# A change to a kernel

A Trainium2 kernel in Tile. Each change is traced through the code before it is run; then its result is given, and at the end why.

## The inputs

From the reference program:

~~~python
D_MODEL = 1024
BATCH = 1
SEQ = 512
DEPTH = 2
GRID_W = 64
CTX_LEN = 256
HEAD_DIM = 64
N_HEADS = D_MODEL // HEAD_DIM
HEADS_A = N_HEADS // 2
HEADS_B = N_HEADS - HEADS_A
GQA_GROUP = 4
KV_A = HEADS_A // GQA_GROUP
KV_B = HEADS_B // GQA_GROUP
WINDOW = 128
Q_BLOCK = 128
HEADS_C = D_MODEL // (2 * HEAD_DIM)
FFN_HIDDEN = ((8 * D_MODEL // 3 + 255) // 256) * 256
ROPE_THETA = 10000.0
EPS = 1e-6
NEG_INF = -1e30
N_EVEN = (DEPTH + 1) // 2
N_ODD = DEPTH // 2
EVEN_IN = (HEADS_A + 2 * KV_A + HEADS_B + 2 * KV_B) * HEAD_DIM
EVEN_OUT = (HEADS_A + HEADS_B) * HEAD_DIM
ODD_IN = 3 * 2 * HEADS_C * HEAD_DIM
ODD_OUT = HEADS_C * 2 * HEAD_DIM
kernel_name = "hybrid_dit_window_axial_diff_prefix"
_drawn_inputs = setup_inputs
def setup_inputs(seed: int = 0) -> dict:
    key = jax.random.key(seed)
    ks = jax.random.split(key, 26)
    f32 = jnp.float32
    def nrm(k, shape, s):
        return jax.random.normal(k, shape, f32) * s
    def gain(k, shape):
        return 1.0 + 0.02 * jax.random.normal(k, shape, f32)
    D, F, d = D_MODEL, FFN_HIDDEN, HEAD_DIM
    return {
        "x": nrm(ks[0], (BATCH, SEQ, D), 1.0),
        "c": nrm(ks[1], (BATCH, D), 1.0),
        "ctx": nrm(ks[2], (BATCH, CTX_LEN, D), 1.0),
        "c_ctx": nrm(ks[3], (D,), 1.0),
        "mod_w": nrm(ks[4], (DEPTH, D, 6 * D), 0.5 * D ** -0.5),
        "mod_b": nrm(ks[5], (DEPTH, 6 * D), 0.02),
        "norm_mix_w": gain(ks[6], (DEPTH, D)),
        "norm_ffn_w": gain(ks[7], (DEPTH, D)),
        "ev_w_in": nrm(ks[8], (N_EVEN, D, EVEN_IN), D ** -0.5),
        "ev_w_out": nrm(ks[9], (N_EVEN, EVEN_OUT, D), EVEN_OUT ** -0.5),
        "ev_qn_a": gain(ks[10], (N_EVEN, d)),
        "ev_kn_a": gain(ks[11], (N_EVEN, d)),
        "ev_qn_b": gain(ks[12], (N_EVEN, d)),
        "ev_kn_b": gain(ks[13], (N_EVEN, d)),
        "ev_sink_a": nrm(ks[14], (N_EVEN, HEADS_A), 0.5),
        "od_w_in": nrm(ks[15], (N_ODD, D, ODD_IN), D ** -0.5),
        "od_w_out": nrm(ks[16], (N_ODD, ODD_OUT, D), ODD_OUT ** -0.5),
        "od_qn": gain(ks[17], (N_ODD, d)),
        "od_kn": gain(ks[18], (N_ODD, d)),
        "od_lq1": nrm(ks[19], (N_ODD, d), 0.1),
        "od_lk1": nrm(ks[20], (N_ODD, d), 0.1),
        "od_lq2": nrm(ks[21], (N_ODD, d), 0.1),
        "od_lk2": nrm(ks[22], (N_ODD, d), 0.1),
        "od_subln": gain(ks[23], (N_ODD, 2 * d)),
        "ffn_w_in": nrm(ks[24], (DEPTH, D, 2 * F), D ** -0.5),
        "ffn_w_out": nrm(ks[25], (DEPTH, F, D), F ** -0.5),
    }
def setup_inputs(seed=0):
    import zlib
    import numpy as np
    out = dict(_drawn_inputs(seed))
    spreads = {}
    factors = {'norm_mix_w': 8.0,
     'norm_ffn_w': 6.625,
     'ev_qn_a': 8.0,
     'ev_kn_a': 8.0,
     'ev_qn_b': 8.0,
     'ev_kn_b': 8.0,
     'ev_sink_a': 8.0,
     'od_qn': 8.0,
     'od_kn': 8.0,
     'od_lq1': 8.0,
     'od_lk1': 8.0,
     'od_lq2': 37.516,
     'od_lk2': 8.0,
     'od_subln': 197.35}
    for name, (base, spread) in spreads.items():
        noise = np.random.default_rng([zlib.crc32(name.encode()), seed]).standard_normal(out[name].shape)
        drawn = base * np.exp(spread * noise) if base else spread * noise
        out[name] = __import__('jax').numpy.asarray(drawn.astype(out[name].dtype))
    for name, factor in factors.items():
        out[name] = (out[name] * factor).astype(out[name].dtype)
    return out
~~~

## The kernel

This version passes the check below. Parts that the changes do not touch are left out, as marked.

~~~python
import math
from contextlib import ExitStack, contextmanager
from itertools import islice
import numpy as np
import concourse.bass as bass
import concourse.tile as tile
from concourse import mybir
from concourse._compat import with_exitstack
F32 = mybir.dt.float32
F32R = mybir.dt.float32r
BF16 = mybir.dt.bfloat16
AF = mybir.ActivationFunctionType
# ... lines 13 to 15 left out
P = 128
D = 1024
KT = D // P
# ... lines 19 to 23 left out
HD = 64
# ... lines 25 to 47 left out
def backbone(es: ExitStack, tc: tile.TileContext, x, c, ctx, c_ctx, mod_w, mod_b, norm_mix_w, norm_ffn_w,
# ... lines 49 to 54 left out
    keep = es.enter_context(tc.tile_pool(name="keep", bufs=1))
# ... lines 56 to 69 left out
        return keep.tile(shape, F32, name=name, tag="raw", bufs=2)
    def acc_tile(name, n=512, one=None):
        if one is None:
# ... lines 73 to 76 left out
    def tr_tile(name, shape, dt=F32, one=None):
        if one is None:
# ... lines 79 to 130 left out
    def mod_steps(l, part, n, new_tile, pool, bank, wide=None, room=("modr", 1)):
        width, pieces = 256, 2
        c0 = part * D + n * width
        ps = p_1.tile([P, width], F32, name="mod", tag=bank) if wide is None else \
# ... lines 135 to 157 left out
    def mod_stream(groups, pool, bank):
# ... lines 159 to 161 left out
        def bank_tile(name, shape):
            one = bank()
            return tr_tile(name, shape) if one is None else p_1.tile(shape, F32, name=name, tag=one)
# ... lines 165 to 214 left out
                for _ in rows.pop():
                    pass
            if full:
                rows.append(sums(full.pop()))
                next(rows[0])
            if len(raws) == 2 or not pieces and raws:
                with behind("evac"):
                    products(*raws.pop(0))
            if pieces:
                load(*pieces.pop(0))
            yield
    def add_mod(l, part, k0, k1, ps, streams):
        mc = modc[l][:, part, k0:k1, 0:streams]
        nc.vector.tensor_tensor(mc, ps, bc(bcol[:, l, part, k0:k1], 2, streams), ALU.add)
        if part in (1, 4):
            f = 0 if part == 1 else 1
            w0 = 16 + 16 * f + 8 * l
            nc.vector.scalar_tensor_tensor(aff[l][:, f, k0:k1, 0:streams], mc, 1.0,
                                           bc(cols[:, w0 + k0:w0 + k1], 2, streams), ALU.add, ALU.mult)
    gmem = {}
    def gate_mem(l, part, i, bank=None):
        ps = tr_tile("gps", [KT, P]) if bank is None else p_1.tile([KT, P], F32, name="gps", tag=bank)
        nc.tensor.transpose(ps, modc[l][:, part, :, i], ident)
        row = small.tile([KT, P], F32, name="grow", tag="grow", bufs=2)
        nc.vector.tensor_copy(row, ps)
        mem = gmem[l, part, i] = dram.tile([KT, P], F32, name="gmem", tag=f"gmem{l}{part}{i}")
        nc.sync.dma_start(mem, row)
    def gate_row(l, part, i, pool):
        if (l, part, i) not in gmem:
            gate_mem(l, part, i)
        g = pool.tile([P, D], F32, name=f"g{i}", tag=f"g{i}")
        with tc.issue_after(turn["load"].ins):
            nc.sync.dma_start(g, dram_rows(gmem[l, part, i].rearrange("k p -> (k p)")))
        return g
    hT = [[keep.tile([P, KT, SEQ], F32R, name=f"hT{j}", tag=f"hT{j}"), None] for j in range(2)]
    def ctx_room(shape, dtype, name):
        return [keep.tile(shape, dtype, name=f"{name}{j}", tag=f"hTc{j}") for j in range(2)]
    def open_ctx():
        for j, new in enumerate(ctx_room([P, KT, TOK - SEQ], F32R, "hTc")):
            hT[j][1] = new
    open_ctx()
    def cols_T(j, s0, s1):
        return hT[j][0][:, :, s0:s1] if s1 <= SEQ else hT[j][1][:, :, s0 - SEQ:s1 - SEQ]
    def tile_T(j, t):
        return cols_T(j, t * P, (t + 1) * P)
    def norm_steps(t, xt, l, f, pool, tags=(("nh", 2), ("nhc", 2)), room=None, bank=tr_tile, to=None, pool_scale=False):
        i = 0 if t < NTX else 1
        h, hc = room or (pool.tile([P, KT, P], F32, name=name, tag=tag, bufs=n)
                         for name, (tag, n) in zip(("nh", "nhc"), tags))
        halves = hc if isinstance(hc, list) else [hc[:, 0:4], hc[:, 4:8]]
        ss = small.tile([P, 1], F32, name="nss", tag="nss")
        xt = xt.rearrange("p (k c) -> p k c", c=P)
        turn["square"] = nc.scalar.activation(h, xt, AF.Square, accum_out=ss)
        r = rsqrt(ss, 1, 1.0 / D, "n")
        if pool_scale:
            turn["pool_scale"] = nc.gpsimd.tensor_scalar(h, xt, r, 1.0, ALU.mult, ALU.mult)
        else:
            turn[f"scaled{t}"] = nc.scalar.activation(h, xt, AF.Copy, scale=r)
        yield
        for g in range(2):
            pt = bank("npt", [P, 4, P])
            for k in range(4):
                turn["npt"] = nc.tensor.transpose(pt[:, k, :], h[:, 4 * g + k, :], ident)
            ks = slice(4 * g, 4 * g + 4)
            for k in range(4):
                kk = 4 * g + k
                sc, sh = aff[l][:, f, kk, i:i + 1], modc[l][:, 3 * f, kk, i:i + 1]
                if g:
                    nc.scalar.activation(halves[g][:, k], pt[:, k, :], AF.Identity, bias=sh, scale=sc)
                else:
                    nc.vector.tensor_scalar(halves[g][:, k], pt[:, k, :], sc, sh, ALU.mult, ALU.add)
            hi, lo = (to(j, g) if to else tile_T(j, t)[:, ks] for j in range(2))
            turn["hi"] = nc.scalar.copy(hi, halves[g])
            (nc.gpsimd if g and not pool_scale else nc.vector).tensor_sub(lo, halves[g], f32(hi))
    def norm_hT(*args, **kw):
        with tc.high_priority(300):
            for _ in norm_steps(*args, **kw):
                pass
    def unit(pool, views, shape, bufs, name, sub=None, new_tile=raw_tile):
        raw = new_tile(shape, name + "r")
# ... lines 295 to 300 stand in the diff
            nc.scalar.copy(hi, raw)
            (sub or nc.vector).tensor_sub(lo, raw, f32(hi))
        return hi, lo
    def load_x(t, back=False):
        xt = keep.tile([P, D], F32, name=f"x{t}", tag="xo", bufs=6)
        src, t0 = (out if back else x, t) if t < NTX else (ctx, t - NTX)
        nc.sync.dma_start(xt, src[0, t0 * P:(t0 + 1) * P, :])
        return xt
    def rope_tables(pool, wq, wk):
        rp = raw_tile([P, NTX, 2, HD], "rp")
        nc.sync.dma_start(rp, rope)
        w = pool.tile([P, 2, HD], F32, name="rw", tag="rw")
        nc.sync.dma_start(w[:, 0, :], dram_rows(wq))
        nc.sync.dma_start(w[:, 1, :], dram_rows(wk))
        nc.vector.tensor_scalar(w[:, 0, :], w[:, 0, :], HD ** -0.5, None, ALU.mult)
        tb = pool.tile([P, 2, NTX, 2, HD], F32, name="rt", tag="rt")
        for j in range(2):
            nc.vector.tensor_tensor(tb[:, j, :, 0, :], rp[:, :, 0, :], bc(w[:, j, :], 1, NTX), ALU.mult)
            sw = swap_pairs(w[:, j, :])
            nc.vector.tensor_tensor(tb[:, j, :, 1, :].rearrange("p t (a b) -> p t a b", b=2),
                                    rp[:, :, 1, :].rearrange("p t (a b) -> p t a b", b=2),
                                    bc(sw, 1, NTX), ALU.mult)
        return w, tb
    def head_tables(pool, wq, wk, nq, nk):
        rp = raw_tile([P, NTX, 2, HD], "rp")
        nc.sync.dma_start(rp, rope)
        n = nq + nk
        w = pool.tile([P, 2, 2, HD], F32, name="rw", tag="rw")
        nc.sync.dma_start(w[:, 0, 0, :], dram_rows(wq))
        nc.sync.dma_start(w[:, 0, 1, :], dram_rows(wk))
        nc.vector.tensor_scalar(w[:, 0, 0, :], w[:, 0, 0, :], HD ** -0.5, None, ALU.mult)
        for j in range(2):
            nc.vector.tensor_copy(w[:, 1, j, :].rearrange("p (a b) -> p a b", b=2), swap_pairs(w[:, 0, j, :]))
        tb = pool.tile([P, NTX, 2, n, HD], F32, name="rt", tag="rt")
        wc = pool.tile([P, n, HD], F32, name="rc", tag="rc")
        for j, h0, m in ((0, 0, nq), (1, nq, nk)):
            nc.vector.tensor_copy(wc[:, h0:h0 + m], bc(w[:, 0, j, :], 1, m))
            for i in range(2):
                wj = bc(bc(w[:, i, j, :], 1, m), 1, NTX)
                nc.vector.tensor_tensor(tb[:, :, i, h0:h0 + m], bc(rp[:, :, i, :], 2, m), wj, ALU.mult)
        return wc, tb
    def rotate_all(raw, h0, n, t, wc, tb, pool):
        sq = pool.tile([P, n * HD], F32, name="sq", tag="qz", bufs=2)
        nc.scalar.activation(sq, raw, AF.Square)
        ss = small.tile([P, n], F32, name="qss", tag="qss")
        nc.vector.tensor_reduce(ss, sq.rearrange("p (h d) -> p h d", d=HD), AX.X, ALU.add)
        r = rsqrt(ss, n, 1.0 / HD, "q")
        y = pool.tile([P, n, HD], F32, name="qy", tag="qy", bufs=2)
        rh = raw.rearrange("p (h d) -> p h d", d=HD)
        if t >= NTX:
            nc.vector.tensor_tensor(y, rh, wc[:, h0:h0 + n], ALU.mult)
            return y, r
        z = pool.tile([P, n, HD], F32, name="qz", tag="qz", bufs=2)
        nc.vector.tensor_tensor(z.rearrange("p h (a b) -> p (h a) b", b=2),
                                swap_pairs(raw), tb[:, t, 1].rearrange("p h (a b) -> p (h a) b", b=2), ALU.mult)
        nc.vector.tensor_tensor(y, rh, tb[:, t, 0], ALU.mult)
        nc.vector.tensor_add(y, y, z)
        return y, r
    def rotate(raw, nq, nk, t, w, tb, pool):
        n = nq + nk
        sq = pool.tile([P, n * HD], F32, name="sq", tag="qz", bufs=2)
        nc.scalar.activation(sq, raw, AF.Square)
        ss = small.tile([P, n], F32, name="qss", tag="qss")
        nc.vector.tensor_reduce(ss, sq.rearrange("p (h d) -> p h d", d=HD), AX.X, ALU.add)
        r = rsqrt(ss, n, 1.0 / HD, "q")
        y = pool.tile([P, n, HD], F32, name="qy", tag="qy", bufs=2)
        rh = raw.rearrange("p (h d) -> p h d", d=HD)
        parts = [p for p in ((0, 0, nq), (1, nq, nk)) if p[2]]
        if t >= NTX:
            for j, h0, m in parts:
                nc.vector.tensor_tensor(y[:, h0:h0 + m], rh[:, h0:h0 + m], bc(w[:, j, :], 1, m), ALU.mult)
            return y, r
        z = pool.tile([P, n, HD], F32, name="qz", tag="qz", bufs=2)
        for j, h0, m in parts:
            sn = tb[:, j, t, 1, :].rearrange("p (a b) -> p a b", b=2)
            nc.vector.tensor_tensor(z[:, h0:h0 + m].rearrange("p h (a b) -> p h a b", b=2),
                                    swap_pairs(rh[:, h0:h0 + m]), bc(sn, 1, m), ALU.mult)
            nc.vector.tensor_tensor(y[:, h0:h0 + m], rh[:, h0:h0 + m], bc(tb[:, j, t, 0, :], 1, m), ALU.mult)
        nc.vector.tensor_add(y, y, z)
        return y, r
# ... lines 381 to 386 left out
    def residual(xt, ps, g, n, pool=None, eng=nc.vector, rb=2):
        tmp = ps if pool is None else pool.tile([P, 512], F32, name="rtmp", tag="rtmp", bufs=rb)
# ... lines 389 to 395 left out
    def weights0(b, wp, subs, new_tile=raw_tile, loads=((0, 1), (), (2,), (3,))):
        qc, kc, vc = ((b * 256, 512 + 64 * b, 640 + 64 * b) if b < 2 else
                      (768 + (b - 2) * 256, 1280 + 64 * (b - 2), 1408 + 64 * (b - 2)))
        for u in range(4):
# ... lines 400 to 410 left out
            hi, lo = (wp.tile([P, 2, 384], F32R, name=f"wi{z}", tag=f"w{z}", bufs=WBUF + 1) for z in ("hi", "lo"))
# ... lines 412 to 414 left out
    def tables0(j, tabs, wp):
        tabs[j] = rope_tables(wp, *((ev_qn_a[0], ev_kn_a[0]) if j == 0 else (ev_qn_b[0], ev_kn_b[0])))
    def in_proj0(b, ws, tabs, wp, st, later, begun={}):
        kT = st.tile([P, 2, TOK], F32R, name="kT", tag="kT")
        vv = st.tile([P, NT, HD], F32, name="vv", tag="vv")
        qs = {}
        yield qs, kT, vv
        for t in CTX_FIRST:
# ... lines 423 to 429 left out
            raw = wp.tile([P, 384], F32, name="qkv", tag="qkv", bufs=2)
            nc.scalar.copy(raw, ps)
            nc.gpsimd.tensor_copy(vv[:, t, :], raw[:, 320:384])
            y, r = rotate(raw[:, 0:320], 4, 1, t, *tabs[b // 2], wp)
            nc.gpsimd.tensor_tensor(y, y, bc(r, 2, HD), ALU.mult)
            qd = wp.tile([P, 4, 2, HD], F32R, name="qd", tag="qd", bufs=2)
            nc.scalar.copy(qd[:, :, 0, :], y[:, 0:4])
            nc.vector.tensor_sub(qd[:, :, 1, :], y[:, 0:4], f32(qd[:, :, 0, :]))
            kd = wp.tile([P, 2, 2, HD], F32R, name="kd", tag="kd", bufs=2)
# ... lines 439 to 441 left out
            def turn_q(t=t, qd=qd):
                pt = tr_tile("qpt", [P, 4, P], F32R)
                for h in range(4):
                    nc.tensor.transpose(pt[:, h, :], qd[:, h].rearrange("p a d -> p (a d)"), identr)
# ... lines 446 to 491 left out
                if isA:
                    mx = small.tile([P, 1], F32, name="mx", tag="mx")
                    nc.vector.tensor_reduce(mx, s, AX.X, ALU.max)
                    nc.vector.scalar_tensor_tensor(nm[:, c1], mx, -1.0, negsink[:, hs + hh:hs + hh + 1],
                                                   ALU.mult, ALU.min)
                else:
                    nc.vector.tensor_reduce(nm[:, c1], s, AX.X, ALU.max, negate=True)
                turn["exp"] = nc.scalar.activation(p[:, :n], s, AF.Exp, bias=nm[:, c1], accum_out=sm[:, c1])
                if not hh:
                    yield
            if isA:
                es_ = small.tile([P, 2], F32, name="es", tag="es")
                nc.gpsimd.tensor_add(es_, nm, sink[:, hs:hs + 2])
                nc.scalar.activation(es_, es_, AF.Exp)
                nc.vector.tensor_add(sm, sm, es_)
            rc = small.tile([P, 2], F32, name="rc", tag="rc")
            nc.vector.reciprocal(rc, sm)
            for hh in range(2):
                p = Pt[2 * hp + hh]
                nc.gpsimd.tensor_scalar(p[:, :n], p[:, :n], rc[:, hh:hh + 1], 1.0, ALU.mult, ALU.mult)
            yield
        av = acc_tile("av", 256, one=1)
        nk = n // P
        for kc in range(nk):
            pt = tr_tile("ppt", [P, 4, P], one=kc % 2)
            cs = slice(kc * P, (kc + 1) * P)
            for h in range(4):
                nc.tensor.transpose(pt[:, h, :], Pt[h][:, cs], ident)
            if kc % 2:
                nc.vector.tensor_copy(P4[:, :, cs], pt)
            else:
                nc.scalar.copy(P4[:, :, cs], pt)
            if kc % 2 or kc == nk - 1:
                yield kc == nk - 1
        for kc in range(nk):
            for j in range(2):
                nc.tensor.matmul(av[64 * j:64 * j + 64, :], vv[:, vt[kc], :], P4[:, j::2, kc * P:(kc + 1) * P],
                                 start=kc == 0, stop=kc == nk - 1)
        nc.scalar.copy(o_t[t][:, 2 * b:2 * b + 2, :].rearrange("p k q -> p (k q)"), av)
    def lambda_rows(mp):
        lqk = mp.tile([HD, 4], F32, name="lqk")
        for j, a in enumerate((od_lq1, od_lk1, od_lq2, od_lk2)):
            nc.sync.dma_start(lqk[:, j:j + 1], a.rearrange("o d -> d o"))
        return lqk
    def neg_lambda(lqk, mp):
        lpr = mp.tile([HD, 2], F32, name="lpr")
        l3 = lqk.rearrange("p (a b) -> p a b", b=2)
        nc.vector.tensor_tensor(lpr, l3[:, :, 0], l3[:, :, 1], ALU.mult)
        lps = tr_tile("lps", [P, 2])
        nc.tensor.matmul(lps, cst[0:HD, C_ONE:C_ONE + P], lpr, start=True, stop=True)
        lex = mp.tile([P, 2], F32, name="lex")
        nc.scalar.activation(lex, lps, AF.Exp)
        nlam = mp.tile([P, 1], F32, name="nlam")
        nc.vector.tensor_tensor(nlam, lex[:, 1:2], lex[:, 0:1], ALU.subtract)
        nc.vector.tensor_scalar(nlam, nlam, -LAM_INIT, None, ALU.add)
        return nlam
    def weight1(h, u, wh, sub, new_tile=raw_tile):
        def views(raw):
            for j in range(3):
                yield raw[:, :, j * P:(j + 1) * P], od_w_in[
                    0, u * 256:(u + 1) * 256, j * D + h * P:j * D + (h + 1) * P].rearrange("(j p) n -> p j n", p=P)
        return unit(wh, views, [P, 2, 384], WBUF, "wi", sub, new_tile)
    class Proj1:
        def __init__(self, h, ws, tabs, wp, st, qp):
            self.h, self.ws, self.wp, self.qp = h, ws, wp, qp
            self.wc, self.tb = tabs
            self.kT = st.tile([P, 2, TOK], F32R, name="kT", tag="kT")
            self.vv = st.tile([P, NT, P], F32, name="vv", tag="vv")
            self.qs = {}
        def width(self, t):
            return 384 if t < NTX else 256
        def sums(self, t, ps, ks):
            project(ps[:, :self.width(t)], t, self.ws, 384 - self.width(t), 384, ks)
        def finish(self, t, ps):
            n, wp, kT, qs = self.width(t), self.wp.pool, self.kT, self.qs
            m, h0 = (n - P) // HD, 0 if t < NTX else 2
            raw = wp.tile([P, 384], F32, name="qkv", tag="qkv", bufs=4)
            nc.scalar.copy(raw[:, :n], ps[:, :n])
            nc.gpsimd.tensor_copy(self.vv[:, t, :], raw[:, n - P:n])
            y, r = rotate_all(raw[:, :n - P], h0, m, t, self.wc, self.tb, wp)
# ... lines 572 to 578 stand in the diff
            kd = wp.tile([P, 2, 2, HD], F32R, name="kd", tag="kd", bufs=3)
            nc.scalar.copy(kd[:, :, 0, :], y[:, nq:nq + 2])
            nc.gpsimd.tensor_sub(kd[:, :, 1, :], y[:, nq:nq + 2], f32(kd[:, :, 0, :]))
            def transposes():
                if nq:
                    pt = tr_tile("qpt", [P, 2, 2, P], F32R)
                    for j in range(2):
                        for a in range(2):
                            nc.tensor.transpose(pt[:, j, a, :], qd[:, j, a].rearrange("p a d -> p (a d)"), identr)
                    qt = self.qp.tile([P, 2, 2, P], F32R, name="qt", tag="qt", bufs=5)
                    nc.scalar.copy(qt, f32(pt))
                    qs[t] = qt
                pk = tr_tile("kpt", [P, 2, P], F32R)
                for a in range(2):
                    nc.tensor.transpose(pk[:, a, :], kd[:, a].rearrange("p a d -> p (a d)"), identr)
                nc.scalar.copy(kT[:, :, t * P:(t + 1) * P], f32(pk))
            return transposes
    def attend1(h, t, state, o_t, nlam, subln, mp):
        qs, kT, vv = state.qs, state.kT, state.vv
        mx = small.tile([P, 2], F32, name="mx", tag="mx")
        sm = small.tile([P, 2], F32, name="sm", tag="sm")
        E = []
        for a in range(2):
            sc = p_sc.pool.tile([P, 1024], F32, name="sc", tag="sc", bufs=2)
            for s0, k0, k1 in ((256, SEQ, TOK), (512, 0, SEQ)):
                so = sc[:, s0:s0 + k1 - k0]
                nc.tensor.matmul(so, qs[t][:, 0, a, :], kT[:, a, k0:k1], start=True, stop=False)
                nc.tensor.matmul(so, qs[t][:, 1, a, :], kT[:, a, k0:k1], start=False, stop=True)
            s = sc[:, 256:256 + TOK]
            nc.vector.tensor_reduce(mx[:, a:a + 1], s, AX.X, ALU.max, negate=True)
            e = mp.tile([P, TOK], F32, name="e", tag="e", bufs=PBUF)
            turn["exp"] = nc.scalar.activation(e, s, AF.Exp, bias=mx[:, a:a + 1], accum_out=sm[:, a:a + 1])
            E.append(e)
        rc = small.tile([P, 2], F32, name="rc", tag="rc")
        nc.vector.reciprocal(rc, sm)
        rt = small.tile([P, 1], F32, name="rt", tag="rt")
        nc.vector.scalar_tensor_tensor(rt, sm[:, 0:1], nlam, rc[:, 1:2], ALU.mult, ALU.mult)
        nc.vector.scalar_tensor_tensor(E[0], E[1], rt, E[0], ALU.mult, ALU.add)
        yield
        vt = [4, 5, 0, 1, 2, 3]
        pts = []
        for g0, m in ((0, 4), (4, 2)):
            pt = tr_tile("ppt", [P, 4, P])
            for a in range(m):
                nc.tensor.transpose(pt[:, a, :], E[0][:, (g0 + a) * P:(g0 + a + 1) * P], ident)
            PT = mp.tile([P, 4, P], F32, name="PT", tag="PT", bufs=3)
            if g0:
                nc.vector.tensor_copy(PT[:, :m], pt[:, :m])
            else:
                nc.scalar.copy(PT, pt)
            pts += [PT[:, a, :] for a in range(m)]
        yield
        av = acc_tile("av", P, one=1)
        for kc, PT in enumerate(pts):
            nc.tensor.matmul(av, PT, vv[:, vt[kc], :], start=kc == 0, stop=kc == NT - 1)
        oc = o_t[t][:, h * P:(h + 1) * P]
        nc.scalar.activation(oc, av, AF.Copy, scale=rc[:, 0:1])
        ss = small.tile([P, 1], F32, name="oss", tag="oss")
        o1 = mp.tile([P, P], F32, name="o1", tag="o1", bufs=2)
        nc.scalar.activation(o1, oc, AF.Square, accum_out=ss)
        r = rsqrt(ss, 1, 1.0 / P, "o")
        nc.vector.scalar_tensor_tensor(oc, oc, r, subln, ALU.mult, ALU.mult)
    def out_load(k, raw):
        turn["load"] = nc.sync.dma_start(raw, od_w_out[0, k * P:(k + 1) * P, :])
        return raw
    def out_unit(raw, hi, lo, sub, pieces=1):
        nc.scalar.copy(hi, raw)
        for p in range(pieces):
            c = slice(p * D // pieces, (p + 1) * D // pieces)
            sub.tensor_sub(lo[:, c], raw[:, c], f32(hi[:, c]))
        return hi, lo
    def out_units0(wp):
        def tile(name, dtype):
            return wp.tile([P, D], dtype, name=name, tag="w", bufs=2 * KT)
        raws = [tile("wor", F32) if k < KT - 2 else raw_tile([P, D], "wor") for k in range(KT)]
        for k, raw in enumerate(raws):
            nc.sync.dma_start(raw, ev_w_out[0, k * P:(k + 1) * P, :])
        for raw in raws:
            hi, lo = tile("woh", F32R), tile("wol", F32R)
            nc.scalar.copy(hi, raw)
            nc.vector.tensor_sub(lo, raw, f32(hi))
            yield hi, lo
    class OutProj:
# ... lines 662 to 666 left out
        def operand(self, t, parts=((0, 4), (4, 8)), bank=tr_tile):
            ohi, olo = tile_T(0, t), tile_T(1, t)
            if self.l == 0:
                if self.xs[t] is None:
# ... lines 671 to 708 left out
        for th, after in (("1", (last_norm, differences)), ("2", (None, last_difference))):
# ... lines 710 to 720 left out
    def gate_up_blocks(l, N, H, order, first_raw, next_raw, ring, ahead, early, tmp, deep, hid, singles, z, after, done=None):
        raw, sums, ops, psum, tmps = {}, {}, {}, {}, {}
# ... lines 723 to 774 left out
        def bank(f, i):
            if (f, i) not in psum:
                b = i if isinstance(i, int) else i[0]
# ... lines 778 to 853 left out
        held = 2
        g = [gate_row(0, 5, i, pool) for i in range(2)]
        for p, tiles in enumerate(((4, 5, 0), (1, 2, 3))):
# ... lines 857 to 899 left out
        held = 4
# ... lines 901 to 983 left out
    wp = Pool("mw0", "right")
# ... lines 985 to 1005 left out
    units = weights0(0, wp.pool, (nc.vector,), start_tile, ((0, 1, 2, 3), (), (), ()))
# ... lines 1007 to 1041 left out
    tables0(0, tabs, wp.pool)
    start.close()
    at = Pool("mix0")
    sink = at.pool.tile([P, 8], F32, name="sink")
    nc.sync.dma_start(sink, dram_rows(ev_sink_a[0]))
    negsink = at.pool.tile([P, 8], F32, name="negsink")
# ... lines 1048 to 1051 left out
    proj = in_proj0(0, ws, tabs, wp.pool, even.pool, due, begun)
# ... lines 1053 to 1073 left out
    def scores0(i):
        if i not in attend:
            b, t = steps[i]
            attend[i] = attend0(b, t, state, o_t, sink, negsink, at.pool)
# ... lines 1078 to 1086 left out
    def mod_run(n):
        for _ in range(n):
            if mods:
                mod_runs.append(mod_steps(*mods.pop(0), raw_tile, at.pool, "acc0"))
# ... lines 1091 to 1097 left out
    units = weights0(1, wp.pool, (nc.gpsimd, nc.vector))
# ... lines 1099 to 1101 left out
    if True:
        for i, (b, t) in enumerate(steps):
# ... lines 1104 to 1107 left out
            if j == 0 and b < 3:
                ws += units
                proj = in_proj0(b + 1, ws, tabs, wp.pool, (even if b % 2 else odd).pool, due)
                nxt = next(proj)
            if j == 4 and b < 2:
                units = weights0(b + 2, wp.pool, (nc.gpsimd, nc.vector))
                next(units)
            if b < 3:
# ... lines 1116 to 1124 left out
                if j == 0 and b == 1:
                    tables0(1, tabs, wp.pool)
# ... lines 1127 to 1141 left out
            if t == 0:
# ... lines 1143 to 1153 left out
                wp.close()
                even.close()
                wp = Pool("w0", "right")
                opa = Pool("opa", "right")
                xs = [None] * NT
                units = out_units0(wp.pool)
# ... lines 1160 to 1204 left out
        at.close()
# ... lines 1206 to 1237 left out
    wp.close()
# ... lines 1239 to 1284 left out
    groups.append([(1, 2, n, 1) for n in range(4)])
    streams = {}
    def mod_hook():
        if not streams:
            streams[0] = mod_stream(groups, mods0[0].pool, lambda: "acc1")
        if next(streams[0], True):
            if gates:
                gate_mem(*gates.pop(0), "acc1")
    gates = [(0, 5, 0), (0, 5, 1), (1, 2, 0)]
    def next_raw0(name):
        return ring.pool.tile([P, 4, P], F32, name="wr", tag="wr", bufs=6)
    if True:
        early = [[z[0][:, 4 * a:4 * a + 4, half:] for z in hT] for a in range(2)]
        gate_up_blocks(0, half, H, block_order(last_norm, differences, last_difference, mod_hook), raw_quarters(),
                       next_raw0, ring.pool, 6, early, tmp.pool, 1, hid_stage, singles, one_z, "scaled4", hid_store)
        tmp.close()
        ring.close()
        blkt.close()
        mods0[0].close()
        blk.close()
        out0 = Pool("out0")
        wlo = Pool("wlo", "right")
        whi = Pool("whi", "right")
        wt = Pool("wt", "right")
        mods1 = Pool("mods1", "right")
        late_norms = {}
        def finish_norm(t):
            def call():
                with tc.high_priority(300):
                    for _ in late_norms[t]:
                        pass
            return call
        def done0(t, n):
            if n == 0:
                return
            if t == 0:
                nc.sync.dma_start(out[0, 0:P, :], xs[0])
            if t in (4, 5, 0):
                late_norms[t] = norm_steps(t, xs[t], 1, 0, out0.pool, (("nh", 2), ("nhc", 1)))
                with tc.high_priority(300):
                    next(late_norms[t])
        rows = [[z[0][:, 2 * a:2 * a + 2, :].rearrange("p a (b c) -> p (a b) c", c=256) for z in hT] for a in range(4)]
        places = [(rows[a], [z[:, a].rearrange("p (t c) -> p t c", c=P) for z in t2]) for a in range(4)]
        raws = [f32(z)[:, 4 * half:5 * half].rearrange("p (t c) -> p t c", c=P) for z in rows4]
        turn["pass"] = 0
        streams[1] = mod_stream([[(1, part, n, 1) for n in range(4)] for part in (3, 4, 5)], mods1.pool,
                                lambda: ("acc1", None)[turn["pass"]])
        def mod_hook1(p, f):
            turn["pass"] = p
            if f % 10 < 9 if p == 0 else f > 7:
                next(streams[1], None)
        ws1 = []
        def small_loads():
            with behind("load"):
                ws1.append(lambda_rows(cp))
        def early_weight(u):
            def room(shape, name):
                w = mods1.pool.tile([P, 4, 256], F32, name=name, tag="mw", bufs=3)
                return w.rearrange("p a b -> p (a b)")[:, :768].rearrange("p (j n) -> p j n", j=2)
            return lambda: ws1.append(weight1(0, u, (whi.pool, wlo.pool), nc.gpsimd, room))
        hooks = {(1, 0): [open_ctx], (1, 3): [finish_norm(4)], (1, 5): [finish_norm(5)], (1, 7): [finish_norm(0)],
                 (1, 8): [small_loads], (1, 10): [lambda: ws1.append(head_tables(wt.pool, od_qn[0], od_kn[0], 2, 2))]}
        hooks |= {(1, 12 + 2 * u): [early_weight(u)] for u in range(4)}
        way_out0(xs, hidm, out0.pool, places, raws, mod_hook1, hooks, done0)
    singles.close()
    p_sc = Pool("p_sc1", space=PSUM)
    fp = out0
    mods1.close()
    wp = Pool("mw1", "right")
    wh = (whi.pool, wlo.pool)
    lqk, tabs = ws1[:2]
    del ws1[:2]
    fp.close()
    at = Pool("mix1")
    states = [Pool(f"state{i}") for i in range(3)]
    state = []
    late = []
    count = 0
    def new_head(ws):
        h = len(state)
# ... lines 1365 to 1371 stand in the diff
                yield t
                state[h].sums(t, ps, range(4, KT))
                late.append((count + 5, state[h].finish(t, ps)))
                yield t
    todo = halves()
    def step():
        nonlocal count
        t = next(todo, None)
        count += 1
        return t
    def turned(always=False):
        if late and (always or late[0][0] <= count):
            late.pop(0)[1]()
    def last_norm0(t):
        h, hc = (raw_tile([P, KT, P], "nhc") if t == 2 and i else keep.tile([P, KT, P], F32, name="nh", tag="xo", bufs=6)
                 for i in range(2))
        with tc.high_priority(300):
            for _ in norm_steps(t, xs[t], 1, 0, None, room=(h, hc), pool_scale=True):
                pass
    if True:
        new_head(ws1)
        first = state[0]
        banks = {t: acc_tile("inps") for t in CTX_FIRST[:2]}
        for t in (0, 2):
            two = p_sc.pool.tile([P, 2, 512], F32, name="inps", tag="sc", bufs=2)
            banks.update({t + a: two[:, a, :] for a in range(2)})
        def ready(t):
            late.append((0, first.finish(t, banks[t])))
        for t in CTX_FIRST[:2]:
            first.sums(t, banks[t], range(KT))
            ready(t)
            last_norm0(t - 3)
        first.sums(0, banks[0], range(4))
        last_norm0(3)
        first.sums(0, banks[0], range(4, KT))
        ready(0)
        for u in range(4):
            for t in range(1, NTX):
                first.sums(t, banks[t], range(2 * u, 2 * u + 2))
                if u == 3:
                    ready(t)
            if u > 1:
                turned()
        for i in range(6):
            step()
            if i:
                turned()
        nlam = neg_lambda(lqk, cp)
        with behind("load"):
            subln = at.pool.tile([P, P], F32, name="subln")
            nc.sync.dma_start(subln, dram_rows(od_subln[0]))
            nc.gpsimd.tensor_scalar(subln, subln, 1.0 - LAM_INIT, 1.0, ALU.mult, ALU.mult)
        xs0, xs1 = xs, [None] * NTX
        gate_mem(1, 5, 0)
        o_t = [keep.tile([P, D], F32, name=f"o{t}", tag="xo", bufs=6) for t in range(NTX)]
        xs = xs1
        attend = {}
        def scores(i):
            h, t = divmod(i, NTX)
            attend[i] = attend1(h, t, state[h], o_t, nlam, subln, at.pool)
            next(attend[i])
        def transposed(i):
            next(attend[i])
        def values(i):
            if i in attend:
                for _ in attend.pop(i):
                    pass
        last = 8 * NTX - 5
        ws, raws = [], []
        def wo(hi, lo, sub=nc.vector, pieces=1):
            with behind("exp"):
                ws.append(out_unit(raws.pop(0), hi, lo, sub, pieces))
        def wo_raw(raw=None):
            raws.append(out_load(len(ws) + len(raws), raw_tile([P, D], "wor") if raw is None else raw))
        for i in range(last - 1):
            scores(i)
            if 0 < i < NTX:
                nc.sync.dma_start(out[0, i * P:(i + 1) * P, :], xs0[i])
            step()
            if i:
# ... lines 1452 to 1479 left out
        def wo1():
            wo(*(wp.pool.tile([P, D], F32R, name="wo", tag="wo", bufs=10) for _ in range(2)),
# ... lines 1482 to 1489 left out
        wp.close()
# ... lines 1491 to 1494 left out
        wp = Pool("w1", "right")
        for _ in range(3):
            wo_raw(wp.pool.tile([P, D], F32, name="wor", tag="wor", bufs=3))
# ... lines 1498 to 1542 left out
        at.close()
        low = Pool("hid_low")
        hidr = {}
        def slot(name, pool, shape=(P, 4, SEQ), dtype=F32):
# ... lines 1547 to 1575 left out
    wp.close()
# ... lines 1577 to 1620 left out
        g2 = Pool("g2")
# ... lines 1622 to 1629 left out
def _constants():
# ... lines 1631 to 1638 left out
    nf = HD // 4
# ... lines 1640 to 1643 left out
    r = np.empty((SEQ, 2, HD), np.float32)
# ... lines 1645 to 1647 left out
    r = np.ascontiguousarray(r.reshape(NTX, P, 2, HD).transpose(1, 0, 2, 3))
# ... lines 1649 to 1657 left out
def kernel(**inputs):
# ... lines 1659 to 1675 left out
    got = tuple(r.results[0][f"out_{i}_dram"] for i in range(len(_OUTS)))
    return got[0]
~~~

## The check

Each version is built for the chip and then run in the instruction-level simulator with its race detector on. The run must end, and the outputs must be finite and agree with the reference within bounds. A version can fail by a data race, a semaphore race, a deadlock, NaN or inf, wrong values, a read of memory that it has not written, or a refusal by the build. The simulator fills memory that was never written with NaN and refuses most reads of bytes that still belong to an earlier tile. Tile gives a tile its slot at its first write; tiles of one tag take their slots in the order in which the code first writes them, while other ready work may be reordered; a deadlock over slots is found when the kernel is built.

## Change 1, to the kernel above

~~~diff
--- before.py
+++ after.py
@@ -295,6 +295,8 @@
         for dst, src in views(raw):
             turn["load"] = nc.sync.dma_start(dst, src)
         p_hi, p_lo = pool if isinstance(pool, tuple) else (pool, pool)
+        if isinstance(pool, tuple) and p_hi is p_lo:
+            bufs = 1
         hi = p_hi.tile(shape, F32R, name=name + "h", tag="whi", bufs=bufs)
         lo = p_lo.tile(shape, F32R, name=name + "l", tag="wlo", bufs=bufs)
         with behind("pool_scale"):
@@ -572,7 +574,7 @@
             nc.gpsimd.tensor_tensor(y, y, bc(r, 2, HD), ALU.mult)
             nq = m - 2
             if nq:
-                qd = wp.tile([P, 2, 2, 2, HD], F32R, name="qd", tag="qd", bufs=3)
+                qd = wp.tile([P, 2, 2, 2, HD], F32R, name="qd", tag="qd", bufs=2)
                 yb = bc(y[:, 0:2], 2, 2)
                 nc.scalar.copy(qd[:, 0], yb)
                 nc.vector.tensor_sub(qd[:, 1], yb, f32(qd[:, 0]))
@@ -1365,7 +1367,7 @@
         state.append(Proj1(h, ws, tabs, wp, states[(7 - h) % 3].pool, at.pool))
     def halves():
         for h in range(1, 8):
-            new_head([weight1(h, u, wh, nc.gpsimd) for u in range(4)])
+            new_head([weight1(h, u, (at.pool, at.pool) if (4 * h + u) % 6 == 5 else wh, nc.gpsimd) for u in range(4)])
             for t in CTX_FIRST:
                 ps = acc_tile("inps", one=0)
                 state[h].sums(t, ps, range(4))
~~~

### Trace

1. The diff, hunk by hunk.
 - `unit`: if `pool` is a tuple of one object twice, `bufs = 1` for tags `whi` and `wlo`.
 - `Proj1.finish`: the `qd` ring in the `mw1` pool goes from 3 slots to 2; shape [P,2,2,2,64] F32R.
 - `halves`: weight units with (4h+u)%6 == 5 go to `(at.pool, at.pool)`; the others stay in `wh`.

2. Which units move? h runs 1 to 7, so 4h+u runs 4 to 31. Hits are 5 (h1,u1), 11 (h2,u3), 17 (h4,u1), 23 (h5,u3) and 29 (h7,u1). At most one unit per head moves, so no head needs two of the single slots at once. `early_weight` passes `(whi.pool, wlo.pool)`, two separate pools, so head 0 keeps WBUF.

3. Can the single slot deadlock? Unit 11 first writes `whi` after unit 5 is released. Unit 5's readers are head 1's `sums`, whose last call, `state[h].sums(t, ps, range(4, KT))` for the last t, comes before the next loop trip's `new_head`. So every reader of 5 is written before the write of 11, and needs nothing from head 2. The same holds for 17, 23 and 29. While unit 11 waits it holds a `raw` slot, but later `raw` tiles belong to later code and head 1's sums need none of them. Closed.

4. Does the `wh` ring still turn? It now gets 4, 6, 7, 8, 9, 10, 12 and so on, in code order, fewer per head than before. WBUF is in a left-out line. Each older unit's readers precede the next head's writes, and a head brings at most the four that it brought before. No new wait cycle arises. Order in `state[h]`'s weight list is still u = 0..3, so `project` meets the same rows.

5. Are the operands legal and written? The at.pool tiles have the same shape and F32R dtype in SBUF. `nc.scalar.copy(hi, raw)` and the GpSimd `tensor_sub(lo, raw, f32(hi))` write them in full, after the DMAs into `raw`. GpSimd touches no PSUM there. No other printed tile of `mix1` uses tag `whi` or `wlo`: it holds `qt`, `e`, `PT`, `o1` and `subln`. Is `at` the right pool when the generator runs? `at = Pool("mix1")` precedes `todo = halves()`, and `at.close()` comes after the attention phase. Closed.

6. `qd` in steady state. A finish in the step with count n appends (n+5); two steps make one tile, so finishes fall at n, n+2 and n+4. `turned` pops the first only when count is n+5, after the third finish. With 2 slots the third `nc.scalar.copy(qd[:, 0], yb)` waits for transposes written later in the code. Is that a cycle? Those transposes read only the first `qd` and `kd`, and need a `tr_tile` bank and a `qt` slot. After its own finish, the third `qd` is read only by its own transposes, four steps further on. Work between them, with its `ppt` tiles, uses earlier heads' queries and keys. Ready transposes may therefore run ahead of the blocked copy.

7. The start is tighter. Context tiles have nq = 0 and write no `qd`. Tiles 0, 1, 2, 3 write four before `turned` reaches tile 0: the two calls at u = 2 and 3 pop 4 and 5. Now `qd` of tile 2 waits for tile 0's transposes and that of tile 3 for tile 1's.
 Do they in turn need `qy` (2 slots)? y0 and y1 are released after qd0, kd0, qd1 and kd1; kd0 takes the third `kd` slot and kd1 waits for tile 4's transposes, all free of qd2. y2 stays held until qd2 is written, so head 1's y for tile 4 waits too, but tile 0's transposes need no y of head 1. Its raw tile needs raw0's slot, released by then. `tr_tile` first writes between are only those of 4 and 5. Tile 1's transposes follow in the same way. No cycle.

8. Races and stale data: Tile derives waits from each tile's accesses, so a reused `qd` slot waits for the PE transposes that read it. Both halves of each `qd` are written before its transposes.

9. Space per partition: two tiles of 2*384*4 = 3072 B add 6144 B to `mix1`; `qd` gives back 2048 B, a net 4096 B in this phase. After `wp.close()` the later `w1` phase carries the 6144 B without that offset. Most pool sizes, and the closes around 1491 to 1494, are left out, so the total cannot be formed. This remains the open risk.

10. Forecast: no printed line gives a cycle, a wrong slot or an unwritten read. The riskiest change is `qd` on two slots, closed by the fact that `transposes` reads only its own `qd` and `kd`. A space refusal ranks next, then a slot deadlock. A pass is expected.

Verdict before the run: it passes the check (chance of passing: 76 in 100).

### Result

The version passed the check. It also gave the right result on a Trainium2 chip.

## Why change 1 passed

A near version deadlocked:

~~~text
DeadlockException: Deadlock detected!
Tile wdh_19169 (needed by I-19171, InstTensorCopy from kernel.py::303) is waiting for a slot of tag 'whi' of pool 'g2' (bufs=1); all of that tag's slots are held by wdh_19159.
Tile wdr_19187 (needed by I-19188, InstDMACopy from kernel.py::296) is waiting for a slot of tag 'raw' of pool 'keep' (bufs=2); all of that tag's slots are held by wdr_19167, wdr_19177.
If the tiles on a line above must be live at the same time, raise bufs= for their tag or give some of them another tag.
  line 1675, in kernel: with _tile.TileContext(nc, schedule_with_timeline_sim=True) as tc:
~~~

From that version to this one:

~~~diff
--- before.py
+++ after.py
@@ -296,5 +296,5 @@
             turn["load"] = nc.sync.dma_start(dst, src)
         p_hi, p_lo = pool if isinstance(pool, tuple) else (pool, pool)
-        if p_hi is p_lo:
+        if isinstance(pool, tuple) and p_hi is p_lo:
             bufs = 1
         hi = p_hi.tile(shape, F32R, name=name + "h", tag="whi", bufs=bufs)
~~~

The easiest place to break is the slot count in `unit`. A caller that gives one pool reaches `(pool, pool)`, so `p_hi is p_lo` holds for it too. The guard `isinstance(pool, tuple) and` confines `bufs = 1` to a tuple of one pool twice, which among the printed callers is only `(at.pool, at.pool)`. A caller that gives a single pool keeps its own `bufs`.

Those moved units are safe on one slot. They are units 5, 11, 17, 23 and 29, at most one per head, and all of a head's `sums` calls are written before the next `new_head`.

The near version lacked only the guard. Its message names tag `whi` of pool `g2` with bufs=1: `wdh_19159` holds the slot, and `wdh_19169` waits for it; its writer, I-19171 at line 303, is `nc.scalar.copy(hi, raw)`. With that copy stuck, both `raw` slots of `keep` stay held by `wdr_19167` and `wdr_19177`, and the DMA for `wdr_19187` waits. The callers in `g2` are left out; likely they need more than one live weight before the first is released.

The rule comes from the message and the code: a tag's slots must cover the tiles live together. The `qd` ring on two slots also built and ran.

The trace in hindsight. The forecast was right. Step 3 decided the moved units: one per head at most, readers written before the next head's write.

Step 4 is false in "fewer per head than before": heads 3 and 6 (units 12 to 15 and 24 to 27) still bring four units to `wh`; the other five later heads bring three.

The trace noted the tuple condition in step 1 but never asked what single-pool callers would get, which is the risk that the near version shows.

Step 4 rested on a left-out WBUF. Step 6 rested partly on left-out loop lines after `if i:`. Step 9 left space open: 6144 B added, 2048 B returned; the successful build settles it. The completed run also settles the slot doubts in steps 6 and 7.

To carry over. When a shared helper lowers `bufs` under a condition, check which existing callers meet that condition, above all where a single pool is expanded into a pair, and count the tiles each keeps live.
